# A change to a kernel

A Trainium2 kernel in raw Bass. Each change is traced through the code before it is run; then its result is given, and at the end why.

## The inputs

From the reference program:

~~~python
D_MODEL = 1024
BATCH = 1
SEQ = 512
DEPTH = 1
D_PLE = 256
HEAD_DIM = 64
ROPE_DIM = HEAD_DIM // 4
ROPE_THETA = 500000.0
N_HEADS_A = 8
N_HEADS_B = 8
WIDTH_A = N_HEADS_A * HEAD_DIM
WIDTH_B = N_HEADS_B * HEAD_DIM
N_IDX_HEADS = 8
IDX_DIM = 64
TOPK_MAX = 256
Q_BLOCK = 128
EPS = 1e-6
NEG = -1e30
SPLITS = (WIDTH_A, HEAD_DIM, HEAD_DIM, WIDTH_A,
          N_IDX_HEADS * IDX_DIM, IDX_DIM, N_IDX_HEADS,
          WIDTH_B, WIDTH_B, WIDTH_B, N_HEADS_B, WIDTH_B)
D_IN = sum(SPLITS)
ROPE_THETA_2 = 10000.0
BLOCK = 128
SWA_HEADS = 8
SWA_KV_HEADS = 2
SWA_GROUP = SWA_HEADS // SWA_KV_HEADS
WINDOW = 128
MLA_HEADS = 8
MLA_NOPE_DIM = 64
MLA_ROPE_DIM = 32
MLA_V_DIM = 64
MLA_QK_DIM = MLA_NOPE_DIM + MLA_ROPE_DIM
Q_LORA_RANK = 384
KV_LORA_RANK = 256
D_FF = -(-8 * D_MODEL // (3 * 256)) * 256
IN_WIDTH = int(sum(IN_SIZES))
IN_OFFSETS = [int(v) for v in np.cumsum(IN_SIZES)[:-1]]
_drawn_inputs = setup_inputs
def setup_inputs(seed=0):
    out = dict(first_inputs(seed))
    for name, value in second_inputs(seed + 1).items():
        if name != "x":
            out[name + "_2"] = value
    return out
def setup_inputs(seed=0):
    import zlib
    import numpy as np
    out = dict(_drawn_inputs(seed))
    spreads = {}
    factors = {'g_post': 4.427,
     'g_ple': 4.707,
     'mix_norm_g_2': 8.0,
     'swa_sinks_2': 182.463,
     'q_norm_g_2': 8.0,
     'kv_norm_g_2': 8.0,
     'ffn_norm_g_2': 5.708,
     'final_norm_g_2': 23.931}
    for name, (base, spread) in spreads.items():
        noise = np.random.default_rng([zlib.crc32(name.encode()), seed]).standard_normal(out[name].shape)
        drawn = base * np.exp(spread * noise) if base else spread * noise
        out[name] = __import__('jax').numpy.asarray(drawn.astype(out[name].dtype))
    for name, factor in factors.items():
        out[name] = (out[name] * factor).astype(out[name].dtype)
    return out
~~~

## The kernel

This version passes the check below. Parts that the changes do not touch are left out, as marked.

~~~python
from contextlib import ExitStack
import numpy as np
import concourse.bass as bass
from concourse import mybir
F32 = mybir.dt.float32
F32R = mybir.dt.float32r
BF16 = mybir.dt.bfloat16
ALU = mybir.AluOpType
ACT = mybir.ActivationFunctionType
P = 128
S = 512
NB = S // P
D = 1024
KD = D // P
DH = 64
# ... lines 16 to 24 left out
DFF = 2816
CH = 2048
# ... lines 27 to 62 left out
    for n, half, freqs in (
        ("1", 8, f(500000.0) ** (-np.arange(8, dtype=f) / f(8))),
        ("2", 32, f(10000.0) ** (-np.arange(0, 64, 2, dtype=f) / f(64))),
        ("3", 16, f(10000.0) ** (-np.arange(0, 32, 2, dtype=f) / f(32))),
    ):
# ... lines 68 to 71 left out
def halves_apart():
    head, half, f = np.meshgrid(np.arange(H), np.arange(2), np.arange(DH // 2), indexing="ij")
    at = S // 2 * (head // 4) + P * half + DH // 2 * (head % 4) + f
# ... lines 75 to 82 left out
def plan_weights():
    chunks, units = [], {}
    def unit(name, rows, per, pieces, heads=1):
        first, n = len(chunks), heads * sum(w for _, _, w in pieces)
        sizes = per if isinstance(per, list) else [per] * (rows // P // per)
        k = 0
        for size in sizes:
            off, ps = 0, []
            for arr, col, w in pieces:
                ps.append((arr, k * P, col, w, off, heads))
                off += w
            assert size * n <= CH
            chunks.append((size, n, ps, k))
            k += size
        units[name] = (first, len(sizes), rows // P, n)
# ... lines 98 to 120 left out
    for i in range(2):
        unit(f"n{i}", D, 4, [(w2, O2_GA + 512 * i, 512)])
# ... lines 123 to 126 left out
    for i in range(2, 4):
        unit(f"n{i}", D, 4, [(w2, O2_GA + 512 * i, 512)])
    for i in range(2):
        for n, arr in (("za", "w_o_swa_2"), ("zb", "w_o_mla_2")):
            unit(f"{n}{i}", WA, 4, [(arr, 512 * i, 512)])
    for i in range(2):
# ... lines 133 to 139 stand in the diff
          UNITS["kvl"][0], UNITS["kvl"][0] + 1, UNITS["ukv"][0]]
LAST_OF = {f + n - 1: name for name, (f, n, _, _) in UNITS.items()}
# ... lines 142 to 157 left out
def side_steps(unit, groups):
    first, n, _, _ = UNITS[unit]
# ... lines 160 to 163 left out
SIDE_FIRST = {"fox": 8, "dsa": 8, "swa": 10, "mla": 8}
# ... lines 165 to 168 left out
def side_count(name, i):
    first = SIDE_FIRST[name]
    done = first + min(SIDE_ALL - first, max(0, i - SIDE_FROM + 1))
    return done + sum(per * max(0, i - start + 1) for start, per in SIDE_TAIL[name])
def side_end(name, tile):
    step = 12 + 4 * (tile % 2) + 16 * (tile // 2)
    return next(i for i in range(NU + 9) if side_count(name, i) >= step)
PAIR_HI_AT, PAIR_LO_AT = {6: 2, 14: 3}, {6: 2, 14: 3}
# ... lines 177 to 182 stand in the diff
    use = {}
    def fill(stage, banks):
        use[stage] = []
        for b in banks:
            use[stage].append((b, count[b]))
            count[b] += 1
# ... lines 189 to 213 left out
    fill("e", four + four)
    fill("norm2", [6, 7]); fill("pg0", four); fill("pg1", four)
    fill("norm3", [6, 7])
    fill("sq", four); fill("norm4", [6, 7]); fill("skv", four)
    fill("ql", four); fill("kvl", four)
    fill("t.sk", [4, 5, 6, 7])
    fill("t.cq", [4, 5, 6]); fill("t.ck", [7, 3])
    attention("swa")
    fill("t.kr", [6]); fill("uqn", four); fill("uqr", [4, 5, 6, 7])
    fill("ukn", four); fill("t.mq", [0, 1]); fill("ukv", [4, 5, 6, 7])
    attention("mla")
# ... lines 225 to 233 stand in the diff
    ctx = ExitStack()
    with ctx:
        def sb(name, shape, dt=F32):
            return ctx.enter_context(nc.sbuf_tensor(name, shape, dt))
        def sem(name):
            return ctx.enter_context(nc.semaphore(name))
        def place(name, offset, shape, dt=F32):
            with ExitStack() as st:
                if offset:
                    st.enter_context(nc.sbuf_tensor("below_" + name, [P, int(offset * 256)], F32))
                return st.enter_context(nc.sbuf_tensor(name, shape, dt))
        rT = sb("rT", [P, NB])
        ident = sb("ident", [P, P])
# ... lines 247 to 258 left out
        qs = sb("qs", [P, 2, H])
        lf_parts = sb("lf_parts", [P, 2, NB * H], F32R)
        sb("pad", [P, 40])
        w_raw = sb("w_raw", [P, 2, CH])
        w_hi = sb("w_hi", [P, 2, CH], F32R)
        w_lo = sb("w_lo", [P, 2, CH], F32R)
        aH = sb("aH", [P, KD, S], F32R)
        aL = sb("aL", [P, KD, S], F32R)
        rB = sb("rB", [P, S])
        ssum = sb("ssum", [P, S])
        sq = sb("sq", [P, 2, S])
        cst = place("cst", 106.5, [P, CST_W - P])
        cum_table = place("cum_table", 127, [P, S], F32R)
        xT = place("xT", 0, [P, KD, S])
# ... lines 273 to 333 left out
        gates2 = ([sgN0[:, j, :] for j in range(NB)] + [sgN1[:, j, :] for j in range(NB)]
                  + [sq[:, 0, :], sq[:, 1, :], ssum[:], sgN2[:]] + [sgN3[:, j, :] for j in range(NB)])
        uH2, uL2 = place("uH2", 40, [P, KD, S], F32R), place("uL2", 56, [P, KD, S], F32R)
# ... lines 337 to 347 stand in the diff
            return cst[:, o - P:o - P + w]
        def rope_tab(name, half):
# ... lines 350 to 354 left out
        w_hi_ready, w_lo_ready, w_used = sem("w_hi_ready"), sem("w_lo_ready"), sem("w_used")
# ... lines 356 to 380 left out
        p_hi_ready, p_lo_ready = sem("p_hi_ready"), sem("p_lo_ready")
        x_new, y_ready = sem("x_new"), sem("y_ready")
# ... lines 383 to 389 stand in the diff
        dve_step, act_step = sem("dve_step"), sem("act_step")
        first_half_hi = sem("first_half_hi")
        last_gate, last_y, last_square = sem("last_gate"), sem("last_y"), sem("last_square")
        rows_moved = sem("rows_moved")
# ... lines 394 to 399 stand in the diff
            return (qbT, kbT)[part][:, j, :].bitcast(F32R)
        def att_done(name):
            b, n = USE[name + ".o"][H - 1]
            return emptied[b], n + 1
        def wait_filled(eng, stage, i):
            b, n = USE[stage][i]
            eng.wait_ge(filled[b], n + 1)
        def wait_emptied(eng, stage, i):
            b, n = USE[stage][i]
            eng.wait_ge(emptied[b], n + 1)
        def bank_of(stage, i):
            return bank[USE[stage][i][0]]
        def empties(ins, stage, i):
            ins.then_inc(emptied[USE[stage][i][0]], 1)
        def wait_used(eng, c):
            if c in LAST_OF:
                wait_filled(eng, LAST_OF[c], len(USE[LAST_OF[c]]) - 1)
            else:
                eng.wait_ge(w_used, sum(1 for i in range(c + 1) if i not in LAST_OF))
# ... lines 419 to 425 left out
        def p_views(a, i, pt, part):
            h, b = a.units[i]
            at = [p_place(a, h, kb, b) for kb in p_order(a, h, b)]
# ... lines 429 to 438 left out
        def qi_ready(eng, part_, k):
            steps_ready, chunks_ready = ((qi_hi, w_hi_ready), (qi_lo, w_lo_ready))[part_]
            if k % 4 == 3:
                eng.wait_ge(chunks_ready, k // 4 + 1)
            else:
                eng.wait_ge(steps_ready, 3 * (k // 4) + k % 4 + 1)
        def qi_done(ins, part_, k):
            steps_ready, chunks_ready = ((qi_hi, w_hi_ready), (qi_lo, w_lo_ready))[part_]
            ins.then_inc(chunks_ready if k % 4 == 3 else steps_ready, 1)
        def summed(n, j):
            return 8 * (n - 1) + j - (1 if n > 3 or j == 8 and n == 3 else 0)
# ... lines 450 to 455 stand in the diff
            landed.append(total[c % 2])
        block = ctx.enter_context(nc.Block())
        @block.sync
        def _(sp_):
            sp_.dma_start(gv[:], dram["gains"]).then_inc(gains_landed, 16)
            xv = dram["xT"].rearrange("(k p) t -> p k t", p=P)
            def load(c):
                if c >= 2:
                    sp_.wait_ge(w_hi_ready, c - 1)
                    sp_.wait_ge(w_lo_ready, c - 1)
                per, n, ps, _ = CHUNKS[c]
                v = w_view(w_raw, c)
                for arr, r0, c0, w, off, heads in ps:
# ... lines 469 to 475 left out
                    sp_.dma_start(v[:, :, off:off + w], src).then_inc(w_landed[c % 2], 16)
            def load_cum(h):
                sp_.dma_start(cB[:, h % 2, :], cum_dram[h:h + 1, :].broadcast_to([P, S])).then_inc(cum_landed[h % 2], 16)
            def stack_head(h):
                sp_.wait_ge(pair_hi_ready, 2 * (h // 2) + 2)
                sp_.wait_ge(pair_lo_ready, 2 * (h // 2) + 2)
                r = slice(DH * (h % 2), DH * (h % 2) + DH)
                hi, lo = ([f(p, h // 2)[r, :] for p in range(2)] for f in (pair_hi, pair_lo))
# ... lines 484 to 487 left out
            arr, _, c0, w, _, _ = CHUNKS[0][2][0]
# ... lines 489 to 497 left out
            for c in range(2, len(CHUNKS)):
# ... lines 499 to 502 left out
                if c == UNITS["vb"][0]:
                    wait_emptied(sp_, "cum", 0)
                    sp_.dma_start(cum_dram, cT[:, :]).then_inc(cum_stored, 16)
                    sp_.wait_ge(cum_stored, 16)
# ... lines 507 to 511 left out
                if c == UNITS["qa"][0]:
                    for h in range(2, H):
                        wait_emptied(sp_, "fox.l", NB * (h - 1) - 1)
                        load_cum(h)
                        stack_head(h)
                if c == UNITS["wo0"][0] + 1:
                    sp_.wait_ge(u_lo_ready, 16)
                    sp_.dma_start(xT[:], xv).then_inc(x_back, 16)
                if c == UNITS["ya0"][0]:
                    sp_.wait_ge(u_lo_ready, 8)
                    sp_.dma_start(pr[:], dram["pT"].rearrange("(k p) t -> p k t", p=P)).then_inc(p_landed, 16)
                if c == UNITS["skv"][0]:
                    sp_.wait_ge(x_new, 16)
                    sp_.dma_start(x_dram, xT[:].rearrange("p k t -> p (k t)")).then_inc(x_stored, 16)
                    wait_filled(sp_, "wo1", NB - 1)
                    sp_.dma_start(rot[:].rearrange("p c t -> p (c t)"), dram["rot"]).then_inc(rot_landed, 16)
# ... lines 528 to 540 stand in the diff
        def _(pool):
            pool.memset(ones[:], 1.0).then_inc(ones_ready, 1)
            next_chunk = [2]
            pool.wait_ge(w_lo_ready, 2)
            def lo_through(c_end):
                for c in range(next_chunk[0], min(c_end + 1, len(CHUNKS))):
                    n = CHUNKS[c][0] * CHUNKS[c][1]
                    if c == UNITS["pg0"][0] + 1:
                        pool.wait_ge(x_new, 5)
                    if c == UNITS["sq"][0] + 1:
                        pool.wait_ge(w_landed[c % 2], landed[c])
                        wait_used(pool, c - 2)
                        for q in range(2):
                            at = slice(q * n // 4, (q + 1) * n // 4)
# ... lines 555 to 558 left out
                    if c in BY_DVE:
                        pool.wait_ge(w_lo_ready, c + 1)
                        next_chunk[0] = c + 1
                        continue
                    pool.wait_ge(w_hi_ready, c + 1)
                    pool.tensor_tensor(out=w_lo[:, c % 2, 0:n], in0=w_raw[:, c % 2, 0:n],
                                       in1=w_hi[:, c % 2, 0:n].bitcast(F32), op=ALU.subtract).then_inc(w_lo_ready, 1)
# ... lines 566 to 572 left out
            def lo_quarter(c, q):
                n = CHUNKS[c][0] * CHUNKS[c][1] // 4
                at = slice(q * n, q * n + n)
                if q == 0:
                    pool.wait_ge(w_hi_ready, c + 1)
                ins = pool.tensor_tensor(out=w_lo[:, c % 2, at], in0=w_raw[:, c % 2, at],
# ... lines 579 to 628 left out
        def _(act):
            nxt = [2]
            def hi_through(c_end):
                for c in range(nxt[0], min(c_end + 1, len(CHUNKS))):
                    n = CHUNKS[c][0] * CHUNKS[c][1]
                    act.wait_ge(w_landed[c % 2], landed[c])
                    if c >= 2:
                        wait_used(act, c - 2)
                    act.activation(w_hi[:, c % 2, 0:n], w_raw[:, c % 2, 0:n], ACT.Copy).then_inc(w_hi_ready, 1)
                    nxt[0] = c + 1
            def ahead(unit):
                first, n, _, _ = UNITS[unit]
                hi_through(first + n)
            def evac(stage, i, dst, src=None, scale=1.0):
                wait_filled(act, stage, i)
                src = bank_of(stage, i)[:] if src is None else src
                empties(act.activation(dst, src, ACT.Copy, scale=scale), stage, i)
# ... lines 646 to 665 left out
            def silu(g, j):
                wait_emptied(act, ("ga", "gb")[g], j)
                t = (gA, gB)[g][:, j, :]
                act.activation(t, t, ACT.Silu).then_inc(gate_ready, 1)
# ... lines 670 to 954 left out
            for i in range(8):
                o = (oA, oB)[i // 4]
                act.wait_ge(*att_done("swa" if i < 4 else "mla"))
                act.activation(uH2[:, i, :], o[:, i % 4, :], ACT.Copy).then_inc(u_hi_ready, 1)
                if i == 3:
                    ahead("za0")
            for q in range(8, 16):
                gate_sigmoid(2, q)
            ahead("zb0")
            sums_high(8, yA2, z_hi, "zb1", "wp0")
            for j in range(KD):
                if j % 4 == 0:
                    ahead(f"wp{j // 4}")
                wait_emptied(act, f"wp{j // 4}", j % 4)
                act.activation(aH[:, j, :], xT[:, j, :], ACT.Copy, scale=gv[:, GV["ffn"] + j:GV["ffn"] + j + 1]).then_inc(a_hi_ready, 1)
# ... lines 970 to 997 stand in the diff
            steps, ropes = [0], [0]
            def link(ins):
                steps[0] += 1
                ins.then_inc(dve_step, 1)
                dve.wait_ge(dve_step, steps[0])
            def once_low(dst, hi, src):
                splits[0] += 1
                dve.wait_ge(split_hi, splits[0])
                dve.tensor_tensor(out=dst, in0=src, in1=hi.bitcast(F32), op=ALU.subtract).then_inc(split_lo, 1)
            def mult(o, a, b):
                return dve.tensor_tensor(out=o, in0=a, in1=b, op=ALU.mult)
            def add_sq(n, j):
                dve.wait_ge(sq_ready, 8 * (n - 1) + j + 1)
                if j == 0:
                    if n > 1:
                        wait_filled(dve, f"norm{n - 1}", 0)
                    dve.tensor_copy(ssum[:], sq[:, 0, :]).then_inc(sum_ready, 1)
                else:
                    dve.wait_ge(sum_ready, summed(n, j))
                    dve.tensor_tensor(out=ssum[:], in0=ssum[:], in1=sq[:, j % 2, :], op=ALU.add).then_inc(sum_ready, 1)
# ... lines 1018 to 1054 left out
            def evac(stage, i, dst, src=None):
                wait_filled(dve, stage, i)
                empties(dve.tensor_copy(dst, bank_of(stage, i)[:] if src is None else src), stage, i)
# ... lines 1058 to 1115 left out
            def low_half(c, q):
# ... lines 1117 to 1123 left out
                ins = dve.tensor_tensor(out=w_lo[:, c % 2, at], in0=w_raw[:, c % 2, at],
# ... lines 1125 to 1272 left out
                    gate_tile("m1", i - 5, gates1[NB + i - 5])
# ... lines 1274 to 1290 left out
            def residual(n, gname, after, gnext):
                for j in range(9):
                    if j < 8:
                        g = gv[:, GV[gname] + j:GV[gname] + j + 1]
                        rows = bank_of("norm3", 1)[:] if n == 2 else rB[:]
                        ins = dve.scalar_tensor_tensor(out=tmp[:, j % 2, :], in0=oT[:, j, :], scalar=g, in1=rows,
# ... lines 1297 to 1427 left out
            for i in range(8):
# ... lines 1429 to 1432 left out
                dve.tensor_tensor(out=uL2[:, i, :], in0=o[:, i % 4, :], in1=uH2[:, i, :].bitcast(F32),
                                  op=ALU.subtract).then_inc(u_lo_ready, 1)
            blend(8, ("za", "zb"), yA2, yB2, z_hi, z_lo, gates2)
            dve.wait_ge(x_back, 32)
            for j in range(9):
                if j < 8:
                    wait_filled(dve, f"wp{j // 4}", j % 4)
                    empties(dve.tensor_tensor(out=xT[:, j, :], in0=bank_of(f"wp{j // 4}", j % 4)[:], in1=xT[:, j, :],
                                              op=ALU.add), f"wp{j // 4}", j % 4)
                if j >= 1:
# ... lines 1443 to 1477 stand in the diff
                b, n = USE[stage][i]
                if n:
                    pe.wait_ge(emptied[b], n)
                return bank[b]
            def fills(ins, stage, i):
                ins.then_inc(filled[USE[stage][i][0]], 1)
            def gemm(unit, in_hi, in_lo, token_major, in_ready=None, between=None, k_first=0, by_rows=False):
                first, n_chunks, _, _ = UNITS[unit]
                for c in range(first, first + n_chunks):
                    if c != first + n_chunks - 1 or by_rows:
                        for k in range(CHUNKS[c][0]):
                            if between and CHUNKS[c][3] + k == UNITS[unit][2] - 1:
                                between()
                            last = CHUNKS[c][3] + k == UNITS[unit][2] - 1
# ... lines 1492 to 1497 left out
            def part(unit, c, j, in_hi, in_lo, token_major, in_ready, k_first, k0, k1, turn=(ROUNDED, REST)):
                first, n_chunks, total, n = UNITS[unit]
                if k0 == 0 and j == 0 and ROUNDED in turn:
                    pe.wait_ge(w_hi_ready, c + 1)
# ... lines 1502 to 1505 left out
                wh, wl = w_view(w_hi, c), w_view(w_lo, c)
                for k in range(k0, k1):
                    kk = CHUNKS[c][3] + k
# ... lines 1509 to 1514 left out
                    if token_major:
                        tok = slice(j * P, (j + 1) * P)
                        o = out_b[:, 0:n]
                        pairs = {ROUNDED: ((ah[:, tok], wh[:, k, :]), (ah[:, tok], wl[:, k, :])), REST: ((al[:, tok], wh[:, k, :]),)}
                    else:
                        col = slice(j * P, (j + 1) * P)
# ... lines 1521 to 1533 left out
            def norm(n, busy=0):
# ... lines 1535 to 1540 left out
                if n == 3:
                    keep_busy(open_bank("sq", 0), 1)
                    for b in range(NB):
                        if b % 2 == 0:
                            pe.wait_ge(*((last_square, 1), (sq_ready, 24))[b // 2])
                        ins = pe.matmul(o[:, b:b + 1], sq[:, 1, b * P:(b + 1) * P], ones[:, 0:1], start=False, stop=True,
                                        skip_group_check=True)
# ... lines 1548 to 1563 left out
            def attention(name, scores, values, sc_, pt, v_stage=None):
                a = ATT[name]
                for i in range(NU + LAG_PV + 1):
                    if i < NU:
# ... lines 1568 to 1577 left out
                        if name == "fox":
                            ins = pe.matmul(o[:, b * P:(b + 1) * P], ident16[:], diag16[:], start=False, stop=True,
                                            skip_group_check=True)
# ... lines 1581 to 1670 left out
            first = UNITS["kb"][0]
# ... lines 1672 to 1694 left out
            for jb in range(NB):
                later = cum_table[:, 0:S - jb * P]
# ... lines 1697 to 1706 left out
            first = UNITS["gb"][0]
# ... lines 1708 to 1771 left out
            first = UNITS["ukv"][0]
# ... lines 1773 to 1782 left out
                      lambda h, kb: mvS[:, kb, h, :, :], sc2, pT2, "ukv")
            for n, u in enumerate(("za0", "zb0", "za1", "zb1")):
# ... lines 1785 to 1790 stand in the diff
                    part("f0", first, j, aH, aL, False, a_ready(3), 0, k, k + 1)
            norm(5)
            for j in range(NB):
# ... lines 1794 to 1826 stand in the diff
def kernel(**inputs):
    import concourse.bacc as bacc
# ... lines 1829 to 1833 left out
    arrays["final_norm_g_2"] = np.ascontiguousarray(np.asarray(inputs["final_norm_g_2"]).reshape(1, D))
    arrays["xT"] = np.ascontiguousarray(np.asarray(inputs["x"])[0].T)
# ... lines 1836 to 1840 left out
    dram = {n: nc.dram_tensor(f"in_{n}", a.shape, mybir.dt.from_np(a.dtype), kind="ExternalInput").ap()
# ... lines 1842 to 1846 left out
~~~

## The check

Each version is built for the chip and then run in the instruction-level simulator with its race detector on. The run must end, and the outputs must be finite and agree with the reference within bounds. A version can fail by a data race, a semaphore race, a deadlock, NaN or inf, wrong values, a read of memory that it has not written, or a refusal by the build. The simulator fills memory that was never written with NaN and refuses most reads of bytes that still belong to an earlier tile. The race detector takes semaphore waits and drains, with what follows from them, as order. Queue order serves between TensorE's matmuls and transposes, except in the row-tile case below; on another engine it does not order a compute instruction's write after an earlier compute instruction's read, whatever the distance. It also counts as data races, when nothing orders them, two engines on one PSUM bank and 32-partition quadrant, reads included; two matmuls from different row tiles of one tiling mode into one bank and quadrant; and two Pool instructions in which different Q7 cores both read or both write the same 16 partitions, the cores being counted from each operand's start partition. A wait on an engine's compute instruction covers its earlier compute instructions. Most reads of SBUF or PSUM bytes last written under another tensor's name are refused, padding included.

## Change 1, to the kernel above

~~~diff
--- before.py
+++ after.py
@@ -133,7 +133,6 @@
         unit(f"wp{i}", D, 4, [("w_out_2", 512 * i, 512)])
     for i in range(DFF // 256):
         unit(f"f{i}", D, 4, [("w_gate_2", 256 * i, 256), ("w_up_2", 256 * i, 256)])
-    unit("down", DFF, 2, [("w_down_2", 0, D)])
     return chunks, units
 CHUNKS, UNITS = plan_weights()
 BY_DVE = [UNITS["ga"][0] + 1, UNITS["gb"][0] + 1, UNITS["pg0"][0], UNITS["sq"][0] + 1, UNITS["skv"][0],
@@ -177,6 +176,10 @@
 ROUNDS_KA, ROUNDS_PAIR, ROUNDS_VB, ROUNDS_NEXT = 2, 7, 1, 1
 PT_W = NB * (NB + 1)
 RING = 5
+PAIRS, EARLY, SUMMED, HT = DFF // 256, 9, 9, S // 2
+STEPS = 2 * PAIRS
+FIRST_FOUR = (("p1", 1, 0), ("p6", 3, 3), ("p5", 2, 1), ("p4", 0, 2))
+LAST_THREE = {"p2": (2, 2), "p7": (1, 1), "p3": (0, 3)}
 LAG_R, LAG_T, LAG_HI, LAG_LO, LAG_PV = 2, 4, 4, 5, 8
 def plan_banks():
     count = [0] * 8
@@ -225,9 +228,12 @@
     for i, n in enumerate(("za0", "zb0", "za1", "zb1", "wp0", "wp1")):
         fill(n, ([0, 3, 6, 7], [1, 2, 4, 5])[i % 2])
     fill("f0", four); fill("norm5", [6, 7])
+    fill("xt", [4, 5, 6, 7] * 2)
     for i in range(1, DFF // 256):
         fill(f"f{i}", four)
-    fill("down", list(range(8)))
+    for product, banks in (("p1", (4, 5)), ("p6", (6, 7)), ("p5", (0, 1)), ("p4", (2, 3)),
+                           ("p2", (4, 5)), ("p7", (6, 7)), ("p3", (0, 1))):
+        fill(product, banks)
     return use
 USE = plan_banks()
 def build(nc, dram, out):
@@ -337,11 +343,17 @@
         yA2, yB2 = place("yA2", 72, [P, KD, S]), place("yB2", 88, [P, 2, S])
         zH2, zL2 = place("zH2", 92, [P, NB, S], F32R), place("zL2", 100, [P, NB, S], F32R)
         z_hi, z_lo = ([t[:, j, :] for t in pair for j in range(NB)] for pair in ((zH2, uH2), (zL2, uL2)))
-        NF = DFF // P
-        fH, fL = place("fH", 16, [P, NF, S], F32R), place("fL", 60, [P, NF, S], F32R)
-        fg, fu = place("fg", 104, [P, 2, S]), place("fu", 108, [P, 2, S])
-        gfin = place("gfin", 104, [P, D])
-        xr = xT[:, :, :].rearrange("p a b -> p (a b)").rearrange("p (b d) -> p b d", b=NB)
+        fg, fu = place("fg", 121, [P, 2, S]), place("fu", 125, [P, 2, S])
+        first_hi, first_lo = ([place(f"first_{n}{j}", 16 + 8 * j + at, [P, 4, HT], F32R) for j in range(EARLY)]
+                              for n, at in (("hi", 0), ("lo", 4)))
+        later = [place(f"later{i}", 4 * i, [P, 4, HT]) for i in range(PAIRS - EARLY)]
+        last_raw = place("last_raw", 88, [P, PAIRS, 3, HT])
+        x_turned, xr = place("x_turned", 72, [P, NB, D]), place("xr", 32, [P, NB, D])
+        m1, gfin = place("m1", 48, [P, 2, S]), place("gfin", 52, [P, D])
+        third_raw, t3 = place("third_raw", 8, [P, CH]), place("t3", 4, [P, S])
+        last_hi, last_lo = ([a[:, 4:7, :].rearrange("p k t -> p (k t)").rearrange("p (r q t) -> p r q t", r=2, q=3)[:, r] for r in range(2)]
+                            + [place(f"last_{n}{r}", 56 + 6 * (r - 2) + at, [P, 3, HT], F32R)[:] for r in (2, 3)]
+                            for n, a, at in (("hi", aH, 0), ("lo", aL, 3)))
         oT, eT = yB, yA
         def tab(name):
             o, w = _C[name]
@@ -383,7 +395,13 @@
         ql_sq, ql_r, ql_scaled = sem("ql_sq"), sem("ql_r"), sem("ql_scaled")
         c_hi_ready, c_lo_ready = sem("c_hi_ready"), sem("c_lo_ready")
         kr_split, q_roped = sem("kr_split"), sem("q_roped")
-        ff_act, ff_prod, ff_hi, ff_lo = sem("ff_act"), sem("ff_prod"), sem("ff_hi"), sem("ff_lo")
+        ff_act, ff_done = sem("ff_act"), sem("ff_done")
+        first_split_hi, first_split_lo = sem("first_split_hi"), sem("first_split_lo")
+        last_split_hi, last_split_lo = sem("last_split_hi"), sem("last_split_lo")
+        down_landed = [sem(f"down_landed{i}") for i in range(3)]
+        down_summed, down_hi, down_lo, down_used = sem("down_summed"), sem("down_hi"), sem("down_lo"), sem("down_used")
+        pre_landed, pre_summed, pre_stored = sem("pre_landed"), sem("pre_summed"), sem("pre_stored")
+        tok_stored, tok_back, fin_sum = sem("tok_stored"), sem("tok_back"), sem("fin_sum")
         fin_ready, fin_sq, fin_rms, stored = sem("fin_ready"), sem("fin_sq"), sem("fin_rms"), sem("stored")
         fin_bias, fin_inv = sem("fin_bias"), sem("fin_inv")
         half_scaled = [sem(f"half_scaled{i}") for i in range(2)]
@@ -394,6 +412,8 @@
         rot_landed, q_hi_moved, q_lo_moved = sem("rot_landed"), sem("q_hi_moved"), sem("q_lo_moved")
         x_dram = nc.dram_tensor("x_scratch", (P, KD * S), F32, kind="Internal").ap()
         cum_dram = nc.dram_tensor("cum_scratch", (H, S), F32, kind="Internal").ap()
+        tok_dram = nc.dram_tensor("tok_scratch", (P, NB * D), F32, kind="Internal").ap()
+        sums_dram = nc.dram_tensor("sums_scratch", (SUMMED, P, 2 * D), F32, kind="Internal").ap()
         def pair_hi(part, j):
             return ((tQ, tK), (oddQ, oddK))[j % 2][part][:, :].bitcast(F32R)
         def pair_lo(part, j):
@@ -450,6 +470,27 @@
         def w_view(buf, c):
             per, n, _, _ = CHUNKS[c]
             return buf[:, c % 2, 0:per * n].rearrange("p (k n) -> p k n", n=n)
+        n_chunks = len(CHUNKS)
+        def down_raw(d):
+            return third_raw[:, :] if d % 3 == 0 else w_raw[:, (n_chunks + d % 3 - 1) % 2, :]
+        def down_part(part_, d):
+            if d % 3 == 2:
+                return (aH, aL)[part_][:, 0:4, :].rearrange("p k t -> p (k t)")
+            return (w_hi, w_lo)[part_][:, (n_chunks + d % 3) % 2, :]
+        def down_landed_by(d):
+            return sum(16 if SUMMED <= i < PAIRS else 32 for i in range(d % 3, d + 1, 3))
+        def down_done(eng, n):
+            if n == PAIRS:
+                wait_filled(eng, "p4", 1)
+            else:
+                eng.wait_ge(down_used, n if n < PAIRS else n - 1)
+        def pair_of(d):
+            k = 2 * (d % PAIRS)
+            return dram["w_down_2"][0, k * P:(k + 2) * P, :].rearrange("(k p) n -> p k n", p=P)
+        def first_slot(j):
+            return j if j < EARLY else j - EARLY
+        def first_raw(j):
+            return later[0] if j < EARLY else later[j - EARLY]
         landed, total = [], [0, 0]
         for c, (per, _, ps, _) in enumerate(CHUNKS):
             total[c % 2] += sum(16 * (per if heads > 1 else 1) for _, _, _, _, _, heads in ps) if c >= 2 else 0
@@ -528,13 +569,40 @@
                 if c == UNITS["za0"][0]:
                     wait_emptied(sp_, "mla.o", H - 1)
                     sp_.dma_start(xT[:].rearrange("p k t -> p (k t)"), x_dram).then_inc(x_back, 16)
-                if c == UNITS["down"][0] + 4:
-                    sp_.wait_ge(ff_lo, NF)
+                if c == UNITS["f3"][0]:
+                    for i in range(8):
+                        wait_emptied(sp_, "xt", i)
+                    sp_.dma_start(tok_dram, x_turned[:].rearrange("p b d -> p (b d)")).then_inc(tok_stored, 16)
+            for d in range(STEPS):
+                if d == 0:
+                    sp_.wait_ge(pre_stored, 32 * SUMMED)
+                elif d < 3:
+                    sp_.wait_ge(w_hi_ready, n_chunks - 2 + d)
+                    sp_.wait_ge(w_lo_ready, n_chunks - 2 + d)
+                else:
+                    sp_.wait_ge(down_lo, d - 2)
+                raw, j = down_raw(d), d % PAIRS
+                if SUMMED <= d < PAIRS:
+                    sp_.dma_start(raw.rearrange("p (k n) -> p k n", n=D), pair_of(d)).then_inc(down_landed[d % 3], 16)
+                elif d < PAIRS:
+                    sp_.dma_start(raw[:, 0:S], pair_of(d)[:, 0, 0:S]).then_inc(down_landed[d % 3], 16)
+                    sp_.dma_start(raw[:, S:CH], sums_dram[j, :, S:CH]).then_inc(down_landed[d % 3], 16)
+                else:
+                    first = sums_dram[j, :, 0:S] if j < SUMMED else pair_of(d)[:, 0, S:D]
+                    sp_.dma_start(raw[:, S:D], first).then_inc(down_landed[d % 3], 16)
+                    sp_.dma_start(raw[:, D:CH], pair_of(d)[:, 1, :]).then_inc(down_landed[d % 3], 16)
+                if d == 7:
+                    sp_.wait_ge(tok_stored, 16)
+                    sp_.wait_ge(down_used, 4)
+                    sp_.dma_start(xr[:].rearrange("p b d -> p (b d)"), tok_dram).then_inc(tok_back, 16)
+                if d == 8:
+                    sp_.wait_ge(down_used, 5)
                     sp_.dma_start(gfin[:], dram["final_norm_g_2"].broadcast_to([P, D])).then_inc(small_landed, 16)
-            for b in range(NB):
-                for half in (1, 0):
+            for n in range(NB):
+                b = (n + 2) % NB
+                for half in (0, 1):
                     at = slice(S * half, S * half + S)
-                    sp_.wait_ge(half_scaled[half], b + 1)
+                    sp_.wait_ge(half_scaled[half], n + 1)
                     sp_.dma_start(out[0, b * P:(b + 1) * P, at], xr[:, b, at]).then_inc(stored, 16)
             sp_.wait_ge(stored, 32 * NB)
         @block.gpsimd
@@ -970,28 +1038,88 @@
                 square(5, j, xT[:, j, :])
             hi_through(UNITS["f0"][0] + 1)
             rms(5)
-            for f in range(DFF // 256):
-                ahead(f"f{f}")
+            def x_out(n):
+                for i in range(4 * n, 4 * n + 4):
+                    evac("xt", i, x_turned[:, i % 4, S * n:S * n + S])
+            def first_high(j):
+                if j >= EARLY:
+                    act.wait_ge(down_used, j - EARLY + 1)
+                elif j == 7:
+                    act.wait_ge(tok_stored, 16)
+                act.wait_ge(ff_done, j + 1)
+                act.activation(first_hi[first_slot(j)][:], first_raw(j)[:], ACT.Copy).then_inc(first_split_hi, 1)
+            def last_high(j):
+                if j < 2:
+                    wait_used(act, n_chunks - 1)
+                elif j < 4:
+                    down_done(act, 7)
+                else:
+                    down_done(act, PAIRS + j - 3)
+                act.activation(last_hi[j % 4], last_raw[:, j], ACT.Copy).then_inc(last_split_hi, 1)
+            def down_high(d):
+                if d == 0:
+                    wait_used(act, n_chunks - 2)
+                elif d < 3:
+                    wait_used(act, n_chunks - 1)
+                else:
+                    down_done(act, d - 2)
+                if d % PAIRS >= SUMMED:
+                    act.wait_ge(down_summed, (PAIRS - SUMMED) * (d // PAIRS) + d % PAIRS - SUMMED + 1)
+                else:
+                    act.wait_ge(down_landed[d % 3], down_landed_by(d))
+                at = slice(0 if d < PAIRS else S, CH)
+                act.activation(down_part(0, d)[:, at], down_raw(d)[:, at], ACT.Copy).then_inc(down_hi, 1)
+            def silu(f):
                 for j in range(2):
                     wait_emptied(act, f"f{f}", j)
                     act.activation(fg[:, j, :], fg[:, j, :], ACT.Silu).then_inc(ff_act, 1)
-                for j in range(2):
-                    t = 2 * f + j
-                    act.wait_ge(ff_prod, t + 1)
-                    act.activation(fH[:, t, :], fg[:, j, :], ACT.Copy).then_inc(ff_hi, 1)
-            hi_through(len(CHUNKS) - 1)
-            for b in range(NB):
+            for f in range(PAIRS - 1):
+                hi_through(UNITS[f"f{f}"][0] + 1)
+                if f > 1:
+                    act.wait_ge(pre_stored, 32 * (f - 1))
+                if f:
+                    act.dma_start(third_raw[:].rearrange("p (k n) -> p k n", n=D), pair_of(f - 1)).then_inc(pre_landed, 16)
+                ahead(f"f{f}")
+                if f == 0:
+                    x_out(0)
+                    x_out(1)
+                silu(f)
+                if f < EARLY:
+                    first_high(f)
+                if f:
+                    act.wait_ge(pre_summed, f)
+                    act.dma_start(sums_dram[f - 1, :, 0:S], t3[:]).then_inc(pre_stored, 16)
+                    act.dma_start(sums_dram[f - 1, :, S:CH], third_raw[:, S:CH]).then_inc(pre_stored, 16)
+            ahead(f"f{PAIRS - 1}")
+            for d in range(3):
+                down_high(d)
+            silu(PAIRS - 1)
+            for d in range(3, PAIRS):
+                down_high(d)
+                if d == 4 or d == 5:
+                    first_high(EARLY + d - 4)
+                if d >= 7:
+                    last_high(d - 7)
+            for d in range(PAIRS, STEPS):
+                down_high(d)
+                if d == PAIRS + 1:
+                    for i in range(2):
+                        wait_filled(act, "p1", i)
+                        empties(act.activation(m1[:, i, :], bank_of("p1", i)[:], ACT.Copy), "p1", i)
+                if 4 <= d - PAIRS + 1 <= PAIRS - 1:
+                    last_high(d - PAIRS + 1)
+            for n in range(NB):
+                b = (n + 2) % NB
                 for half in range(2):
-                    i = 2 * b + half
-                    wait_filled(act, "down", i)
-                    act.activation(sq[:, half, :], bank_of("down", i)[:], ACT.Square,
+                    act.wait_ge(fin_sum, 2 * n + half + 1)
+                    act.activation(sq[:, half, :], xr[:, b, S * half:S * half + S], ACT.Square,
                                    accum_out=qs[:, half, b:b + 1]).then_inc(fin_sq, 1)
-                act.wait_ge(fin_bias, b + 1)
-                act.wait_ge(fin_sq, 2 * b + 2)
+                act.wait_ge(fin_bias, n + 1)
+                act.wait_ge(fin_sq, 2 * n + 2)
                 act.activation(rT[:, b:b + 1], qs[:, 1, b:b + 1], ACT.Sqrt, scale=1.0 / D,
                                bias=qs[:, 0, 4 + b:5 + b]).then_inc(fin_rms, 1)
-                act.wait_ge(fin_inv, b + 1)
-                act.wait_ge(fin_ready, b + 1)
+                act.wait_ge(fin_inv, n + 1)
+                act.wait_ge(fin_ready, n + 1)
                 act.activation(xr[:, b, 0:S], xr[:, b, 0:S], ACT.Copy, scale=qs[:, 1, 4 + b:5 + b]).then_inc(half_scaled[0], 1)
         @block.vector
         def _(dve):
@@ -1443,35 +1571,142 @@
                     low_x(3, j - 1, "ffn")
                     add_sq(5, j - 1)
             rms(5)
-            for f in range(DFF // 256):
-                if f:
-                    dve.wait_ge(ff_lo, 2 * f)
+            def minus(o, a, b):
+                return dve.tensor_tensor(out=o, in0=a, in1=b, op=ALU.subtract)
+            def plus(o, a, b):
+                return dve.tensor_tensor(out=o, in0=a, in1=b, op=ALU.add)
+            def sums_into(w11, w12, w21, w22):
+                link(minus(w12, w12, w11))
+                link(minus(w22, w22, w12))
+                return minus(w21, w21, w22)
+            def pre_sums(j):
+                dve.wait_ge(pre_landed, 16 * (j + 1))
+                w11, w12, w21, w22 = (third_raw[:, S * i:S * i + S] for i in range(4))
+                minus(t3[:], w22, w12)
+                sums_into(w11, w12, w21, w22).then_inc(pre_summed, 1)
+            def down_sums(d):
+                dve.wait_ge(down_landed[d % 3], down_landed_by(d))
+                w11, w12, w21, w22 = (down_raw(d)[:, S * i:S * i + S] for i in range(4))
+                if d < PAIRS:
+                    sums_into(w11, w12, w21, w22).then_inc(down_summed, 1)
+                else:
+                    minus(w12, w22, w12).then_inc(down_summed, 1)
+            def down_low(d):
+                dve.wait_ge(down_hi, d + 1)
+                at = slice(0 if d < PAIRS else S, CH)
+                minus(down_part(1, d)[:, at], down_raw(d)[:, at], down_part(0, d)[:, at].bitcast(F32)).then_inc(down_lo, 1)
+            def first_low(j):
+                dve.wait_ge(first_split_hi, j + 1)
+                minus(first_lo[first_slot(j)][:], first_raw(j)[:], first_hi[first_slot(j)][:].bitcast(F32)).then_inc(first_split_lo, 1)
+            def last_low(j):
+                dve.wait_ge(last_split_hi, j + 1)
+                minus(last_lo[j % 4], last_raw[:, j], last_hi[j % 4].bitcast(F32)).then_inc(last_split_lo, 1)
+            def gates_out(f):
                 for j in range(2):
                     wait_filled(dve, f"f{f}", j)
                     empties(mult(fg[:, j, :], bank_of(f"f{f}", j)[:], rB[:]), f"f{f}", j)
                 for j in range(2):
                     wait_filled(dve, f"f{f}", 2 + j)
                     empties(mult(fu[:, j, :], bank_of(f"f{f}", 2 + j)[:], rB[:]), f"f{f}", 2 + j)
-                    wait_emptied(dve, f"f{f}", 2 + j)
-                    dve.wait_ge(ff_act, 2 * f + j + 1)
-                    mult(fg[:, j, :], fg[:, j, :], fu[:, j, :]).then_inc(ff_prod, 1)
-                for j in range(2):
-                    t = 2 * f + j
-                    dve.wait_ge(ff_hi, t + 1)
-                    dve.tensor_tensor(out=fL[:, t, :], in0=fg[:, j, :], in1=fH[:, t, :].bitcast(F32),
-                                      op=ALU.subtract).then_inc(ff_lo, 1)
+            def operands(f):
+                raw = first_raw(f)
+                wait_emptied(dve, f"f{f}", 2)
+                dve.wait_ge(ff_act, 2 * f + 1)
+                mult(raw[:, 1:3, :].rearrange("p q t -> p (q t)"), fg[:, 0, :], fu[:, 0, :])
+                wait_emptied(dve, f"f{f}", 3)
+                dve.wait_ge(ff_act, 2 * f + 2)
+                mult(last_raw[:, f, 2, :], fg[:, 1, 0:HT], fu[:, 1, 0:HT])
+                link(mult(raw[:, 0, :], fg[:, 1, HT:S], fu[:, 1, HT:S]))
+                link(plus(raw[:, 2, :], raw[:, 2, :], raw[:, 0, :]))
+                link(minus(raw[:, 3, :], raw[:, 2, :], raw[:, 1, :]))
+                minus(last_raw[:, f, 0, :], last_raw[:, f, 2, :], raw[:, 3, :])
+                minus(last_raw[:, f, 1, :], raw[:, 0, :], raw[:, 3, :]).then_inc(ff_done, 1)
+            for f in range(PAIRS - 1):
+                if f:
+                    pre_sums(f - 1)
+                gates_out(f)
+                if f == 0:
+                    for i in range(8):
+                        wait_filled(dve, "xt", i)
+                operands(f)
+                if f < EARLY:
+                    first_low(f)
+            down_low(0)
+            gates_out(PAIRS - 1)
+            for d in range(1, 3):
+                down_low(d)
+            dve.wait_ge(pre_stored, 32 * SUMMED)
+            operands(PAIRS - 1)
+            for d in range(3, PAIRS):
+                if d >= SUMMED:
+                    down_sums(d)
+                down_low(d)
+                if d == 4 or d == 5:
+                    first_low(EARLY + d - 4)
+                if d >= 7:
+                    last_low(d - 7)
+            for d in range(PAIRS, PAIRS + 2):
+                down_low(d)
+            dve.wait_ge(tok_back, 16)
+            def corner(product, first_token, column):
+                for i in range(2):
+                    at = xr[:, first_token + i, S * column:S * column + S]
+                    wait_filled(dve, product, i)
+                    empties(plus(at, bank_of(product, i)[:], at), product, i)
+            corner("p6", 0, 1)
+            corner("p5", 2, 1)
+            extra = [(t, c, i) for t, c in ((0, 1), (2, 1), (2, 0)) for i in range(2)]
+            for d in range(PAIRS + 2, STEPS):
+                if d - PAIRS >= SUMMED:
+                    down_sums(d)
+                down_low(d)
+                if d == PAIRS + 2:
+                    corner("p4", 2, 0)
+                if 4 <= d - PAIRS + 1 <= PAIRS - 1:
+                    last_low(d - PAIRS + 1)
+                if d == PAIRS + 3:
+                    for i in range(2):
+                        wait_emptied(dve, "p1", i)
+                    for product in ("p6", "p5", "p4"):
+                        wait_emptied(dve, product, 1)
+                if d >= PAIRS + 3 and extra:
+                    first_token, column, i = extra.pop(0)
+                    at = xr[:, first_token + i, S * column:S * column + S]
+                    plus(at, at, m1[:, i, :])
             dve.wait_ge(small_landed, 48)
             low_at, high_at = slice(0, S), slice(S, D)
-            for b in range(NB):
-                dve.wait_ge(fin_sq, 2 * b + 1)
+            def fin_add(n):
+                b, i = (n + 2) % NB, n % 2
+                for half, at in enumerate((low_at, high_at)):
+                    product = "p7" if n < 2 else ("p2", "p3")[half]
+                    wait_filled(dve, product, i)
+                    plus(xr[:, b, at], bank_of(product, i)[:], xr[:, b, at]).then_inc(fin_sum, 1)
+            def fin_gain(n):
+                b = (n + 2) % NB
+                dve.wait_ge(fin_sq, 2 * n + 1)
                 dve.tensor_scalar(qs[:, 0, 4 + b:5 + b], qs[:, 0, b:b + 1], 1.0 / D, EPS,
                                   ALU.mult, ALU.add).then_inc(fin_bias, 1)
-                mult(xr[:, b, low_at], bank_of("down", 2 * b)[:], gfin[:, low_at]).then_inc(fin_ready, 1)
-                dve.wait_ge(fin_rms, b + 1)
+                mult(xr[:, b, low_at], xr[:, b, low_at], gfin[:, low_at]).then_inc(fin_ready, 1)
+            def fin_scale(n):
+                b = (n + 2) % NB
+                dve.wait_ge(fin_rms, n + 1)
                 dve.reciprocal(qs[:, 1, 4 + b:5 + b], rT[:, b:b + 1]).then_inc(fin_inv, 1)
-                dve.wait_ge(fin_inv, b + 1)
-                dve.scalar_tensor_tensor(out=xr[:, b, high_at], in0=bank_of("down", 2 * b + 1)[:], scalar=qs[:, 1, 4 + b:5 + b],
+                dve.wait_ge(fin_inv, n + 1)
+                dve.wait_ge(fin_sum, 2 * n + 2)
+                dve.scalar_tensor_tensor(out=xr[:, b, high_at], in0=xr[:, b, high_at], scalar=qs[:, 1, 4 + b:5 + b],
                                          in1=gfin[:, high_at], op0=ALU.mult, op1=ALU.mult).then_inc(half_scaled[1], 1)
+            fin_add(0)
+            fin_add(1)
+            fin_gain(0)
+            fin_gain(1)
+            fin_scale(0)
+            fin_scale(1)
+            fin_add(2)
+            fin_gain(2)
+            fin_scale(2)
+            fin_add(3)
+            fin_gain(3)
+            fin_scale(3)
         @block.tensor
         def _(pe):
             def open_bank(stage, i):
@@ -1785,6 +2020,12 @@
                 gemm(u, uH2, uL2, False, u_from(None, 16 + 4 * (n % 2)), k_first=4 * (n % 2))
             for n in range(2):
                 gemm(f"wp{n}", z_hi, z_lo, False, u_from(None, 24))
+            def turn_x(n):
+                for i in range(4 * n, 4 * n + 4):
+                    o = open_bank("xt", i)
+                    for j in range(4):
+                        ins = pe.transpose(o[:, j * P:(j + 1) * P], xT[:, 4 * n + j, (i % 4) * P:(i % 4 + 1) * P], ident[:])
+                    fills(ins, "xt", i)
             first = UNITS["f0"][0]
             for k in range(CHUNKS[first][0]):
                 for j in range(NB):
@@ -1794,33 +2035,55 @@
                 part("f0", first + 1, j, aH, aL, False, a_ready(3), 0, 0, CHUNKS[first + 1][0])
                 if j == 1:
                     spread(5)
+                    turn_x(0)
+            turn_x(1)
             for f in range(1, DFF // 256):
                 gemm(f"f{f}", aH, aL, False)
-            for i in (4, 5, 6, 7, 0, 1, 2, 3):
-                b, half = i // 2, i % 2
-                o = open_bank("down", i)
-                for j in range(4):
-                    pe.matmul(o[:, j * P:(j + 1) * P], xT[:, 4 * half + j, b * P:(b + 1) * P], ident[:], start=(j == 0), stop=False,
-                              is_transpose=True, skip_group_check=True)
-            first, n_chunks, _, _ = UNITS["down"]
-            for c in range(first, first + n_chunks):
-                pe.wait_ge(w_hi_ready, c + 1)
-                pe.wait_ge(w_lo_ready, c + 1)
-                wh, wl = w_view(w_hi, c), w_view(w_lo, c)
-                pe.wait_ge(ff_lo, min(2 * (c - first) + 2, NF))
-                per = CHUNKS[c][0]
-                for i in range(8):
-                    b, half = i // 2, i % 2
-                    tok, col = slice(b * P, (b + 1) * P), slice(512 * half, 512 * half + 512)
-                    for k in range(per):
-                        kk = (c - first) * per + k
-                        for m, (l, r) in enumerate(((fH, wh), (fH, wl), (fL, wh))):
-                            ins = pe.matmul(bank_of("down", i)[:], l[:, kk, tok], r[:, k, col],
-                                            start=False, stop=(kk == NF - 1 and m == 2), skip_group_check=True)
-                    if c == first + n_chunks - 1:
-                        fills(ins, "down", i)
-                if c != first + n_chunks - 1:
-                    ins.then_inc(w_used, 1)
+            def product(name, i, d, hi, lo, w_at, start, stop):
+                tok = slice(i * P, (i + 1) * P)
+                col = slice(S * w_at, S * w_at + S)
+                wh, wl = (down_part(part_, d)[:, col] for part_ in range(2))
+                for m, (l, r) in enumerate(((hi, wh), (hi, wl), (lo, wh))):
+                    ins = pe.matmul(bank_of(name, i)[:], l[:, tok], r, start=start and m == 0, stop=stop and m == 2,
+                                    skip_group_check=True)
+                return ins
+            for d in range(PAIRS):
+                pe.wait_ge(down_lo, d + 1)
+                pe.wait_ge(first_split_lo, d + 1)
+                for name, q, w_at in FIRST_FOUR:
+                    hi, lo = first_hi[first_slot(d)][:, q, :], first_lo[first_slot(d)][:, q, :]
+                    for i in range(2):
+                        if d == 0:
+                            open_bank(name, i)
+                        ins = product(name, i, d, hi, lo, w_at, d == 0, d == PAIRS - 1)
+                        if d == PAIRS - 1:
+                            fills(ins, name, i)
+                if d != PAIRS - 1:
+                    ins.then_inc(down_used, 1)
+            def last(name, i, d):
+                q, w_at = LAST_THREE[name]
+                j = d - PAIRS
+                if d == PAIRS:
+                    open_bank(name, i)
+                return product(name, i, d, last_hi[j % 4][:, q, :], last_lo[j % 4][:, q, :], w_at, False, d == STEPS - 1)
+            for d in range(PAIRS, STEPS - 3):
+                pe.wait_ge(down_lo, d + 1)
+                pe.wait_ge(last_split_lo, d - PAIRS + 1)
+                for name in ("p2", "p7", "p3"):
+                    for i in range(2):
+                        ins = last(name, i, d)
+                ins.then_inc(down_used, 1)
+            for i in range(2):
+                for d in range(STEPS - 3, STEPS):
+                    pe.wait_ge(down_lo, d + 1)
+                    pe.wait_ge(last_split_lo, d - PAIRS + 1)
+                    ins = last("p7", i, d)
+                fills(ins, "p7", i)
+            for i in range(2):
+                for name in ("p2", "p3"):
+                    for d in range(STEPS - 3, STEPS):
+                        ins = last(name, i, d)
+                    fills(ins, name, i)
 NAMES = ["w_in", "w_branch_a", "w_branch_b", "w_merge", "w_out", "w_ple", "w_ple_gate", "b_forget",
          "w_in_2", "swa_sinks_2", "w_uq_2", "w_ukv_2", "w_o_swa_2", "w_o_mla_2", "w_out_2", "w_gate_2",
          "w_up_2", "w_down_2"]
~~~

### Trace

1. Hunks in order.
- Plan: unit `down` goes. Constants PAIRS=11, EARLY=9, SUMMED=9, STEPS=22 arrive. Bank stages `xt` and p1 to p7 replace `down`.
- Buffers: `fH`, `fL` go. `first_hi/lo`, `later`, `last_raw`, `x_turned`, `xr`, `m1`, `third_raw`, `t3` and `last_hi/lo` are placed over dead storage.
- Semaphores: `ff_done`, `down_*`, `pre_*`, `tok_*`, `fin_sum` and split counters. DRAM scratch `tok_dram`, `sums_dram`.
- Sync: streams `w_down_2` in 22 steps and moves the turned x through DRAM.
- ACT, DVE, PE: a Winograd product of 2x2 blocks, with weight sums made beforehand.

2. Is the algebra right? `operands` gives raw1=A11, raw0=A22, raw2=A21+A22, raw3=raw2-A11, last2=A12, last0=A12-raw3, last1=A22-raw3. `sums_into` gives slot 1 = B12-B11, slot 3 = B22-slot 1, slot 2 = B21-slot 3. FIRST_FOUR pairs p1=(A11,B11), p6=(raw3,slot 3), p5=(raw2,slot 1), p4=(A22,slot 2). LAST_THREE gives p2=(A12,B21), p7=(last1,B22-B12), p3=(last0,B22). Banks 4,5 sum p1+p2; 6,7 sum p6+p7; 0,1 sum p5+p3. The corners add p6 and m1 to (0,1), p5 and m1 to (2,1), p4 and m1 to (2,0). Each quadrant receives its Winograd sum, with p4's sign reversed inside slot 2. Values agree.

3. Do the placed buffers collide? In KiB: first slots 16+8j, slot 8 ending at 88; `x_turned` 72 to 88; `last_raw` 88 to 121; `fg` 121, `fu` 125. Slot 7 falls on `x_turned`, and `first_high(7)` has `act.wait_ge(tok_stored, 16)`. `xr` 32 to 48 covers slots 2 and 3; its load waits for `down_used` 4. `gfin` 52 to 56 is in slot 4, and waits for 5. `last_hi/lo` for r=2,3 lie at 56 to 68, slots 5 and 6; `down_done(act, 7)` covers both. `later[1]` at 4 overlaps `t3`; `dve.wait_ge(pre_stored, 32 * SUMMED)` precedes `operands(10)`. `later[0]` on `xT` is written only after every `xt` fill. These close.

4. Weight ring of three. d=1 raw is w_raw slot n_chunks%2, last used by chunk n-2, and waits `w_hi_ready` for n-1; d=2 waits for n. For d>=3, `down_lo >= d-2` means step d-3 is split. `down_done(act, d-2)` frees the split copy: d=14 needs 12, and the count asked is 11, because d=10 signals by filling. The last is d=21: done 19, count 18. PE gives 10 increments and then 8 for d=11..18, which is 18. The count is met.

5. Could ACT, DVE and PE block each other? `first_high(9)` at ACT's d=4 needs `down_used` 1, already reached for `down_high(4)`. DVE has `first_low(9)` at its own d=4. PE's d=9 needs `first_split_lo` 10. At d=11 PE opens p2 after ACT copies p1, placed after `down_high(12)`, which needs only ten steps done. p7 and p3 wait for DVE corners after `down_low(12)`. SP's d=12 waits for `down_lo` 10. No cycle appears.

6. Late products. p2 with start=False adds onto p1 in bank 4 after `open_bank` waits for its emptying. By the Trainium skill's page on PSUM, a matmul without `first_mm` adds where the bit is set, and ACT or DVE reads do not change the bits. p1's first matmul at d=0 has start true. Accumulation is sound.

7. DMA counters. ACT loads `third_raw` for pair f-1 after `pre_stored` 32(f-1): f=2 waits 32, f=9 waits 256. One load is in flight at a time. `down_landed_by(3)` is 64 with two DMAs per step, d=3 being issued after step 0 is consumed. No partial count is ambiguous.

8. DVE order within `operands`: the first three products are covered by `link` on raw0, then raw2 and raw3 are linked. The next trip rewrites raw only after `pre_sums` has linked. The final two reads are thereby covered. For f=0 to f=1 the links of `pre_sums(0)` do this.

9. DVE order within `pre_sums`. The lines are `minus(t3[:], w22, w12)`, then `sums_into(w11, w12, w21, w22)`, whose first line is `link(minus(w12, w12, w11))`. With S=512, w12 is `third_raw[:, 512:1024]`. The first instruction reads it as in1, and the second writes it. Does anything stand between? The first has no `then_inc`, and `link` issues its instruction before incrementing and waiting, so its wait comes after the write is issued. The prior wait, `pre_landed >= 16*(j+1)`, concerns the load and precedes both. No third engine intervenes.

10. Does queue order suffice? The stated check says that on an engine other than TensorE, queue order does not order a write after an earlier read, at any distance. The page on VectorE describes a drain between operations, but it is a start gap and no explicit drain stands in the code. The pair is unordered for j=0 and again at every j up to 8. The second read, of w22, is safe: its overwrite comes after the linked wait, which covers the earlier instruction.

11. Similar spots elsewhere. `down_sums` for d<11 starts directly with the in-place w12 subtraction after the landing wait, so no earlier reader is open. For d>=11 it has one instruction. The extras on `xr` follow `wait_emptied` on the corners; `fin_add` follows `down_low(20)`, whose `down_hi` depends on `down_summed` raised after the extras. These are ordered; only step 9 stays open.

12. Weighing. Arithmetic, banks, counters and placement hold in the printed lines; left-out helpers are hidden. The unordered read and overwrite of `third_raw[:, 512:1024]` exists on every schedule, first at `pre_sums(0)`. The forecast is a data race report.

Verdict before the run: it fails with a data race (chance of passing: 10 in 100).

### Result

The version deadlocked.

~~~text
DeadlockException: Deadlock detected!
simulate(): machine quiescent with 8 timeline(s) still parked — deadlock:
  Core 0: ACT waits for DVE, DVE waits for ACT.
  Core 0: ACT is stuck at I-2936 (EventSemaphore, just before kernel.py:1123): fin_inv (Sem213) is 0 and must be >= 1. DVE I-5924 (Reciprocal, kernel.py:1693) would add 1, but comes 2 instructions after I-5921, where DVE is stuck; 3 more instructions would add to it.
  Core 0: DVE is stuck at I-5921 (TensorScalarPtr, kernel.py:1687): fin_sq (Sem209) is 2 and must be >= 3. ACT I-2939 (Activation, kernel.py:1115) would add 1, but comes 2 instructions after I-2936, where ACT is stuck; 5 more instructions would add to it.
  Core 0: SP is stuck at I-518 (DMACopy, kernel.py:606): half_scaled0 (Sem214) is 0 and must be >= 1. ACT I-2937 (Activation, kernel.py:1123) would add 1, but comes 1 instruction after I-2936, where ACT is stuck; 3 more instructions would add to it.
  Core 0: PE is stuck at I-12938 (EventSemaphore, just after kernel.py:2047): barrier_Pool_Activation_PE_DVE_SP_release (Sem97) is 0 and must be >= 1. PL I-12945 (EventSemaphore) would add 4, but comes 1 instruction after I-12944, where PL is stuck.
  Core 0: PL is stuck at I-12944 (EventSemaphore, just after kernel.py:632): barrier_Pool_Activation_PE_DVE_SP_gather (Sem96) is 1 and must be >= 4. ACT I-12935 (Drain, just after kernel.py:1123) would add 1, but comes 21 instructions after I-2936, where ACT is stuck; 2 more ins
~~~

## Trying a fix

The message, cut at its end, has ACT waiting for `fin_inv` >= 1 (value 0) and DVE for `fin_sq` >= 3 (value 2). ACT's trip n=0 raises `fin_sq` to 2, then needs `fin_inv` 1 before trip n=1 squares anything. DVE runs `fin_gain(0)`, then `fin_gain(1)`, which waits for 2*1+1 = 3. The reciprocal giving `fin_inv` 1 stands behind it, in `fin_scale(0)`. The added line `fin_gain(1)` before `fin_scale(0)` closes the cycle; SP, PE and PL merely follow. A repair must finish token block n=0 on DVE before asking for n=1. Swapping these calls does so without altering ACT's loop; n=2 and n=3 already alternate. The separate unordered overwrite in `pre_sums`, found in steps 9 and 10, gets a `link` on its first subtraction.

~~~diff
--- before.py
+++ after.py
@@ -1583,5 +1583,5 @@
                 dve.wait_ge(pre_landed, 16 * (j + 1))
                 w11, w12, w21, w22 = (third_raw[:, S * i:S * i + S] for i in range(4))
-                minus(t3[:], w22, w12)
+                link(minus(t3[:], w22, w12))
                 sums_into(w11, w12, w21, w22).then_inc(pre_summed, 1)
             def down_sums(d):
@@ -1699,6 +1699,6 @@
             fin_add(1)
             fin_gain(0)
+            fin_scale(0)
             fin_gain(1)
-            fin_scale(0)
             fin_scale(1)
             fin_add(2)
~~~

After the swap, `fin_scale(0)` needs only `fin_rms` 1, which ACT gives after `fin_bias` 1, and its reciprocal frees ACT for `fin_sq` 3. The extra `link` orders the read of `w12` before its overwrite; `steps` counts it, so later waits shift together. The chief risk is that the deadlock hid a race or wrong values in the new product, or that a left-out line counts on `dve_step`. The printed buffers and counts seem consistent, so passing is likelier than not. Chance of passing: 82 in 100.

The patched version passed the check.

The run confirms the two edits together, but not on a chip. The swap cures the cycle; the `link` adds a wait in each `pre_sums`, and the pass does not show that it was needed. The forecast's "needs only `fin_rms` 1" is false: `fin_scale(0)` also waits for `fin_inv` 1 and `fin_sum` 2. Nor "must" block 0 be finished first: of `fin_scale(0)`, only the reciprocal has to precede `fin_gain(1)`. No other place shows the cycle.

## Why change 1 failed

The rule is that each engine takes its waits in program order, and the message shows it by counting each missing increment as instructions after the one where its engine is stuck. Before the change, one DVE trip per `b` gave bias, product and reciprocal, so ACT's trip for that `b` could always end before DVE asked for the next square. A chip would hang as well, since the Trainium skill's page on debugging hangs names unsatisfiable semaphore waits as a cause; no chip run is shown.

The trace in hindsight. No step visited the interleaving of `fin_add`, `fin_gain` and `fin_scale` with ACT's final loop. Step 5 ended "No cycle appears" after tracing the weight stream, the operand splits and the bank hand-overs, but not the tail. Step 11 touched `fin_add` alone. Writing ACT's first trip beside DVE's calls would have shown the crossing.

Steps 9, 10 and 12 predicted a race in `pre_sums` on `third_raw[:, 512:1024]`. The failing run reported a deadlock and no race, and the patched version orders that pair with a `link`. On the chip, the Trainium skill's VectorE page says that after a DVE op the next one does not start until the pipe empties, though an instruction that is not held starts earlier. Step 12 made that pair its forecast and left the deadlock unseen.

To carry over. When a change splits a tail into per-block helpers whose calls are interleaved on one engine, write both engines' wait and increment sequences for the first two blocks, and check that no wait whose increment the other engine makes only after finishing block n stands before an increment that it needs to finish block n. A wait for block n+1 that is met without that engine, such as those in `fin_add(1)`, may come first.
